# A change to a kernel

A Trainium2 kernel in Tile. Each change is traced through the code before it is run; then its result is given, and at the end why.

## The reference

~~~python
import jax, jax.numpy as jnp
from jax import lax
import numpy as np
D_MODEL = 1024
BATCH = 1
SEQ = 256
DEPTH = 1
DEC_BATCH = 1
DEC_SEQ = 1024
PAST_LEN = 128
N_GROUPS = 4
D_POOL = D_MODEL
D_CONV = D_MODEL
D_FNET = D_MODEL
G_POOL = D_POOL // N_GROUPS
G_FNET = D_FNET // N_GROUPS
POOL_WINDOWS = (2, 4, 8, 16)
CONV_WIDTH = 31
CONV_PAD = CONV_WIDTH // 2
D_FF = 4 * D_MODEL
D_PLE = 256
N_BRANCH = 3
D_IN = D_POOL + 2 * D_CONV + D_FNET + N_BRANCH * D_MODEL
SPLITS = (D_POOL, D_POOL + 2 * D_CONV, D_POOL + 2 * D_CONV + D_FNET)
EPS = 1e-6
kernel_name = "hybrid_pool_conv_fourier_encoder"
def rmsnorm(x, g):
    xf = x.astype(jnp.float32)
    y = xf * lax.rsqrt(jnp.mean(xf * xf, axis=-1, keepdims=True) + EPS)
    return (y * g.astype(jnp.float32)).astype(x.dtype)
def layernorm(x, g, b):
    xf = x.astype(jnp.float32)
    mu = jnp.mean(xf, axis=-1, keepdims=True)
    xc = xf - mu
    var = jnp.mean(xc * xc, axis=-1, keepdims=True)
    y = xc * lax.rsqrt(var + EPS) * g.astype(jnp.float32) + b.astype(jnp.float32)
    return y.astype(x.dtype)
def pool_mixer(u, w, scale):
    B, S, _ = u.shape
    uf = u.astype(jnp.float32).reshape(B, S, N_GROUPS, G_POOL)
    c = jnp.concatenate([jnp.zeros((B, 1, N_GROUPS, G_POOL), jnp.float32),
                         jnp.cumsum(uf, axis=1)], axis=1)
    t = np.arange(S)
    means = []
    for gi, win in enumerate(POOL_WINDOWS):
        lo = np.maximum(t - win // 2, 0)
        hi = np.minimum(t + win // 2 - 1, S - 1)
        cnt = (hi - lo + 1).astype(np.float32)
        cg = c[:, :, gi, :]
        means.append((cg[:, hi + 1] - cg[:, lo]) / jnp.asarray(cnt)[None, :, None])
    pooled = (jnp.stack(means, axis=2) - uf).astype(u.dtype)
    y = jnp.einsum('bsgc,gcd->bsgd', pooled, w).reshape(B, S, D_MODEL)
    return y * scale
def conv_mixer(u2, conv_w, conv_b, ln_g, ln_b, w_out):
    a, g = jnp.split(u2, 2, axis=-1)
    v = a * jax.nn.sigmoid(g)
    v = lax.conv_general_dilated(v, conv_w[:, None, :], window_strides=(1,),
                                 padding=[(CONV_PAD, CONV_PAD)],
                                 dimension_numbers=('NWC', 'WIO', 'NWC'),
                                 feature_group_count=D_CONV) + conv_b
    v = jax.nn.silu(layernorm(v, ln_g, ln_b))
    return v @ w_out
def fnet_mixer(u, w):
    B, S, _ = u.shape
    uf = u.astype(jnp.float32).reshape(B, S, N_GROUPS, G_FNET)
    f = jnp.fft.fft2(uf, axes=(1, 3), norm='ortho').real.astype(u.dtype)
    return jnp.einsum('bsgc,gcd->bsgd', f, w).reshape(B, S, D_MODEL)
def trunk(x, p, norm_mix_g, w_in, b_gate, pool_w, pool_scale, conv_w, conv_b,
          conv_ln_g, conv_ln_b, conv_out_w, fnet_w, w_o, norm_ff_g, w_ff1, w_ff2,
          norm_ple_g, w_ple_gate, w_ple_proj, final_norm_g):
    h = x
    B, S, _ = x.shape
    for i in range(DEPTH):
        xn = rmsnorm(h, norm_mix_g[i])
        z = xn @ w_in[i]
        u_pool, u_conv, u_fnet, gate_pre = jnp.split(z, SPLITS, axis=-1)
        gates = jax.nn.sigmoid(gate_pre + b_gate[i]).reshape(B, S, N_BRANCH, D_MODEL)
        y_a = pool_mixer(u_pool, pool_w[i], pool_scale[i])
        y_b = conv_mixer(u_conv, conv_w[i], conv_b[i], conv_ln_g[i], conv_ln_b[i], conv_out_w[i])
        y_c = fnet_mixer(u_fnet, fnet_w[i])
        merged = gates[:, :, 0] * y_a + gates[:, :, 1] * y_b + gates[:, :, 2] * y_c
        h = h + merged @ w_o[i]
        hf = rmsnorm(h, norm_ff_g[i]) @ w_ff1[i]
        h = h + jnp.square(jax.nn.relu(hf)) @ w_ff2[i]
        pg = jax.nn.sigmoid(rmsnorm(h, norm_ple_g[i]) @ w_ple_gate[i])
        h = h + (p[i] @ w_ple_proj[i]) * pg
    return rmsnorm(h, final_norm_g)
def setup_inputs(seed: int = 0) -> dict:
    key = jax.random.key(seed)
    ks = jax.random.split(key, 24)
    def nrm(k, shape, scale):
        return jax.random.normal(k, shape, jnp.float32) * scale
    def gain(k, shape):
        return 1.0 + 0.02 * jax.random.normal(k, shape, jnp.float32)
    L, D = DEPTH, D_MODEL
    return {
        "x_prompt": nrm(ks[0], (BATCH, SEQ, D), 1.0),
        "x_sample": nrm(ks[1], (DEC_BATCH, DEC_SEQ, D), 1.0),
        "p_prompt": nrm(ks[2], (DEPTH, BATCH, SEQ, D_PLE), 1.0),
        "p_sample": nrm(ks[3], (DEPTH, DEC_BATCH, DEC_SEQ, D_PLE), 1.0),
        "norm_mix_g": gain(ks[4], (L, D)),
        "w_in": nrm(ks[5], (L, D, D_IN), D ** -0.5),
        "b_gate": nrm(ks[6], (L, N_BRANCH * D), 0.02),
        "pool_w": nrm(ks[7], (L, N_GROUPS, G_POOL, G_POOL), G_POOL ** -0.5),
        "pool_scale": gain(ks[8], (L, D)),
        "conv_w": nrm(ks[9], (L, CONV_WIDTH, D_CONV), CONV_WIDTH ** -0.5),
        "conv_b": nrm(ks[10], (L, D_CONV), 0.02),
        "conv_ln_g": gain(ks[11], (L, D_CONV)),
        "conv_ln_b": nrm(ks[12], (L, D_CONV), 0.02),
        "conv_out_w": nrm(ks[13], (L, D_CONV, D), D_CONV ** -0.5),
        "fnet_w": nrm(ks[14], (L, N_GROUPS, G_FNET, G_FNET), G_FNET ** -0.5),
        "w_o": nrm(ks[15], (L, D, D), D ** -0.5),
        "norm_ff_g": gain(ks[16], (L, D)),
        "w_ff1": nrm(ks[17], (L, D, D_FF), D ** -0.5),
        "w_ff2": nrm(ks[18], (L, D_FF, D), D_FF ** -0.5),
        "norm_ple_g": gain(ks[19], (L, D)),
        "w_ple_gate": nrm(ks[20], (L, D, D), D ** -0.5),
        "w_ple_proj": nrm(ks[21], (L, D_PLE, D), D_PLE ** -0.5),
        "final_norm_g": gain(ks[22], (D,)),
    }
def reference(x_prompt, x_sample, p_prompt, p_sample, norm_mix_g, w_in, b_gate, pool_w,
              pool_scale, conv_w, conv_b, conv_ln_g, conv_ln_b, conv_out_w, fnet_w, w_o,
              norm_ff_g, w_ff1, w_ff2, norm_ple_g, w_ple_gate, w_ple_proj, final_norm_g):
    y_prompt = trunk(x_prompt, p_prompt, norm_mix_g, w_in, b_gate, pool_w, pool_scale, conv_w,
                     conv_b, conv_ln_g, conv_ln_b, conv_out_w, fnet_w, w_o, norm_ff_g, w_ff1,
                     w_ff2, norm_ple_g, w_ple_gate, w_ple_proj, final_norm_g)
    y_sample = trunk(x_sample, p_sample, norm_mix_g, w_in, b_gate, pool_w, pool_scale, conv_w,
                     conv_b, conv_ln_g, conv_ln_b, conv_out_w, fnet_w, w_o, norm_ff_g, w_ff1,
                     w_ff2, norm_ple_g, w_ple_gate, w_ple_proj, final_norm_g)
    return (y_prompt, y_sample)
_first_inputs = setup_inputs
def setup_inputs(seed=0):
    import zlib
    import numpy as np
    out = dict(_first_inputs(seed))
    spreads = {}
    factors = {'norm_mix_g': 4.44,
     'b_gate': 8.0,
     'pool_scale': 63.68,
     'conv_b': 39.118,
     'conv_ln_g': 200.0,
     'conv_ln_b': 200.0,
     'norm_ff_g': 13.89,
     'norm_ple_g': 200.0,
     'final_norm_g': 22.523,
     'w_ple_gate': 25.136,
     'p_prompt': 8.0,
     'p_sample': 8.0,
     'w_ple_proj': 8.0}
    for name, (base, spread) in spreads.items():
        noise = np.random.default_rng([zlib.crc32(name.encode()), seed]).standard_normal(out[name].shape)
        drawn = base * np.exp(spread * noise) if base else spread * noise
        out[name] = __import__('jax').numpy.asarray(drawn.astype(out[name].dtype))
    for name, factor in factors.items():
        out[name] = (out[name] * factor).astype(out[name].dtype)
    return out
_narrow_inputs = setup_inputs
def setup_inputs(seed=0):
    out = dict(_narrow_inputs(seed))
    wider = {'conv_ln_g': 4.23,
     'conv_ln_b': 4.32,
     'fnet_w': 3.9,
     'norm_ple_g': 4.55,
     'final_norm_g': 3.19}
    for name, times in wider.items():
        mean = out[name].mean()
        out[name] = (mean + times * (out[name] - mean)).astype(out[name].dtype)
    return out
_drawn_inputs = setup_inputs
def setup_inputs(seed=0):
    import zlib
    import numpy as np
    out = dict(_drawn_inputs(seed))
    spreads = {}
    factors = {}
    for name, (base, spread) in spreads.items():
        noise = np.random.default_rng([zlib.crc32(name.encode()), seed]).standard_normal(out[name].shape)
        drawn = base * np.exp(spread * noise) if base else spread * noise
        out[name] = __import__('jax').numpy.asarray(drawn.astype(out[name].dtype))
    for name, factor in factors.items():
        out[name] = (out[name] * factor).astype(out[name].dtype)
    return out
~~~

## The kernel

This version passes the check below. Parts that the changes do not touch are left out, as marked.

~~~python
from collections import deque
import numpy as np
import concourse.bass as bass
import concourse.tile as tile
from concourse import mybir
F32 = mybir.dt.float32
F32R = mybir.dt.float32r
AF = mybir.ActivationFunctionType
ALU = mybir.AluOpType
P = 128
KT = 8
S = 1024
R = 256
T = S + R
SLOT = 1288
WIDE = 1328
GAP = 15
TAPS = 31
CW = S + GAP + R
NB = ((0, 512), (512, 512), (1024, 256))
EW, OW = 642, 638
EPS = 1e-6
V_GMIX, V_GFF, V_GPLE, V_GFIN, V_BG, V_PS, V_CB, V_LG, V_LB, V_CWT = 0, 8, 16, 24, 32, 56, 64, 72, 80, 88
NV = V_CWT + KT * TAPS
NEDGE = 4 * 40
NCONST = NV + P + 10 + 1 + NEDGE
class Weights:
    def __init__(self, nc, pool, units):
        self.nc, self.pool, self.units = nc, pool, units
        self.raw, self.split = {}, {}
        self.loaded = self.prepared = self.at = 0
    def load(self, upto):
        while self.loaded < min(upto, len(self.units)):
            i = self.loaded
            self.raw[i] = self.pool.tile([P, 1024], F32, tag="wr", bufs=2, name=f"wr{i}")
            self.nc.sync.dma_start(out=self.raw[i], in_=self.units[i][1])
            self.loaded += 1
    def load_into(self, tiles):
        for t in tiles:
            self.nc.sync.dma_start(out=t[:, :1024], in_=self.units[self.loaded][1])
            self.raw[self.loaded] = t[:, :1024]
            self.loaded += 1
    def prepare(self, upto):
        nc = self.nc
        while self.prepared < min(upto, len(self.units)):
            i = self.prepared
            self.load(i + 1)
            raw = self.raw.pop(i)
            eng = self.units[i][0]
            hi = self.pool.tile([P, 1024], F32R, tag="wh", bufs=3, name=f"wh{i}")
            lo = self.pool.tile([P, 1024], F32R, tag="wl", bufs=3, name=f"wl{i}")
            if eng in "dq":
                nc.vector.tensor_copy(out=hi, in_=raw)
            else:
                nc.scalar.activation(out=hi, in_=raw, func=AF.Copy)
            (nc.gpsimd if eng in "pq" else nc.vector).tensor_tensor(
                out=lo, in0=raw, in1=hi[:, :].bitcast(F32), op=ALU.subtract)
            self.split[i] = (hi, lo)
            self.prepared += 1
    def next(self, ahead=2, loads=3):
        i = self.at
        self.at += 1
        self.prepare(i + 1 + ahead)
        self.load(i + loads + ahead)
        return self.split.pop(i)
def trunk_tile(tc, nc, a):
    from contextlib import ExitStack
    with ExitStack() as ctx:
        _trunk(ctx, tc, nc, a)
def _trunk(ctx, tc, nc, a):
    cp = ctx.enter_context(tc.tile_pool(name="const", bufs=1))
    wp = ctx.enter_context(tc.tile_pool(name="wts", bufs=2))
    bp = ctx.enter_context(tc.tile_pool(name="big", bufs=1))
    dp = ctx.enter_context(tc.tile_pool(name="spill", bufs=1, space=bass.MemoryType.DRAM))
    pm = ctx.enter_context(tc.tile_pool(name="pm", bufs=2, space=bass.MemoryType.PSUM))
    pq = ctx.enter_context(tc.tile_pool(name="pq", bufs=2, space=bass.MemoryType.PSUM))
    ctx.enter_context(tc.manual_schedule(engines={mybir.EngineType.SP}))
    dve, act, pe, pool, sp = nc.vector, nc.scalar, nc.tensor, nc.gpsimd, nc.sync
    BUFS = dict(R=16, F=8, v=2, c=2, q=2, s=3)
    count = [0]
    def slot(tag, dt=F32, name="x"):
        count[0] += 1
        cols = WIDE if tag in "vc" else SLOT
        return bp.tile([P, cols], dt, tag=tag, bufs=BUFS[tag], name=f"{name}{count[0]}")
    def spill(cols, name):
        count[0] += 1
        return dp.tile([P, cols], F32, tag=f"{name}{count[0]}", name=f"d_{name}{count[0]}")
    def mm_psum():
        count[0] += 1
        return pm.tile([P, 1536], F32, tag="mm", name=f"mm{count[0]}")
    def sm_psum():
        count[0] += 1
        return pq.tile([P, 512], F32, tag="sm", name=f"sm{count[0]}")
    def f32(ap):
        return ap.bitcast(F32)
    cst = cp.tile([P, NCONST], F32, name="cst")
# ... lines 97 to 104 left out
    mean_col = cp.tile([P, 1], F32, name="mean_col")
    dve.memset(mean_col, 1.0 / 1024.0)
    def vec(base, i):
        return cst[:, base + i:base + i + 1]
    bg = deque()
    def pump(budget):
        while bg and budget > 0:
            try:
                budget -= next(bg[0])
            except StopIteration:
                bg.popleft()
    def drain():
        pump(1e9)
    def passes(ps, w, x, wc, xo, blocks, first, last):
        (wh, wl), (xh, xl) = w, x
        for n, (ww, xx) in enumerate(((wh, xh), (wh, xl), (wl, xh))):
            for po, xb, size in blocks:
                ins = pe.matmul(ps[:, po:po + size], ww[:, wc:wc + P], xx[:, xo + xb:xo + xb + size],
                                start=first and n == 0, stop=last and n == 2)
        return ins
    TB = tuple((b, b, n) for b, n in NB)
    def mtile(ps, w, xs, wcs, blocks=TB, xo=0, first=True, last=True):
        for j, (x, wc) in enumerate(zip(xs, wcs)):
            passes(ps, w, x, wc, xo, blocks, first and j == 0, last and j == len(xs) - 1)
    def split(src, tag, name, cols=T, lo_tag=None, eng=dve):
        hi = slot(tag, dt=F32R, name=name + "h")
        lo = slot(lo_tag or tag, dt=F32R, name=name + "l")
        act.activation(out=hi[:, :cols], in_=src[:, :cols], func=AF.Copy)
        eng.tensor_tensor(out=lo[:, :cols], in0=src[:, :cols], in1=f32(hi[:, :cols]), op=ALU.subtract)
        return hi, lo
    def token_rsqrt(ss, lo=0, hi=T):
        n = (hi - lo) // P
        pc = sm_psum()
        for j in range(n):
            pe.matmul(pc[:, j:j + 1], ss[:, lo + j * P:lo + (j + 1) * P], ones_col, start=True, stop=True)
        count[0] += 1
        c = cp.tile([P, 10], F32, tag="cmp", bufs=2, name=f"cmp{count[0]}")
        r = cp.tile([P, 10], F32, tag="cmr", bufs=2, name=f"cmr{count[0]}")
        dve.tensor_scalar(out=c[:, :n], in0=pc[:, :n], scalar1=1.0 / 1024.0, scalar2=EPS,
                          op0=ALU.mult, op1=ALU.add)
        pool.tensor_tensor(out=r[:, :n], in0=c[:, :n], in1=mhalf[:, :n], op=ALU.pow)
        return r
    def token_rows(r, dst, lo=0, hi=T, by_dma=True):
        n = (hi - lo) // P
        if by_dma:
            ps = sm_psum()
            pe.matmul(ps[:n, :P], r[:, :n], ident, start=True, stop=True)
            count[0] += 1
            rt = cp.tile([10, P], F32, tag="cmt", bufs=1, name=f"cmt{count[0]}")
            act.activation(out=rt[:n, :], in_=ps[:n, :P], func=AF.Copy)
            d = dp.tile([1, T], F32, tag=f"rt{count[0]}", name=f"d_rt{count[0]}")
            sp.dma_start(out=d[:, lo:hi].rearrange("o (j p) -> (o j) p", p=P), in_=rt[:n, :])
            sp.dma_start(out=dst[:, lo:hi], in_=d[:, lo:hi].to_broadcast([P, hi - lo]))
            return
        for j0 in range(0, n, 4):
            ps = sm_psum()
            m = min(4, n - j0)
            for j in range(m):
                pe.matmul(ps[:, j * P:(j + 1) * P], r[:, j0 + j:j0 + j + 1].to_broadcast([P, P]), ident,
                          start=True, stop=True)
            act.activation(out=dst[:, lo + j0 * P:lo + (j0 + m) * P], in_=ps[:, :m * P], func=AF.Copy)
    def token_stat(ss, dst, by_dma=True):
        token_rows(token_rsqrt(ss), dst, by_dma=by_dma)
    def stat_steps(ss, dst, k0, k1):
        r = []
        return {k0: lambda: r.append(token_rsqrt(ss)), k1: lambda: token_rows(r[0], dst)}
    w_in = a["w_in"]
    folded = [spill(1024, "wf") for _ in range(8)]
    pool_in = [spill(2048, "wp") for _ in range(4)]
    w_fold = a["w_fold"]
    units = [("d", a["w_proj"][0]), ("d", a["w_proj"][1]), ("d", a["w_fnet"][0]), ("d", w_fold[6]), ("p", w_fold[7])]
    units += [("d", a["w_fnet"][1])] + [("p", w_fold[i]) for i in (4, 5, 2, 3, 0, 1)]
    units += [("p", pool_in[g][:, n * 1024:(n + 1) * 1024]) for g in (3, 2, 1, 0) for n in (1, 0)]
    units += [("a", w_in[24]), ("a", w_in[25])]
    units += [("a", folded[g]) for g in range(4)]
    units += [("a", a["w_sp"])]
    units += [("a", folded[4 + g]) for g in range(4)]
    for i in range(8):
        units += [("p", w_in[8 + i]), ("p", w_in[i])]
        if i < 7:
            units += [("p", w_in[26 + 2 * i]), ("p", w_in[27 + 2 * i])]
    units += [("p", w_in[40 + i]) for i in range(8)]
    units += [("d", a["w_conv"][i]) for i in range(8)]
    units += [("d", a["w_o"][i]) for i in range(8)]
    for j in range(8):
        units += [("d", a["w_ff1"][4 * j + i]) for i in range(4)]
        units += [("d", a["w_ff2"][4 * j + i]) for i in range(4)]
    units += [("q", a["w_gate"][i]) for i in range(8)] + [("p", a["w_gate"][i]) for i in range(5)]
    def row_tile(name):
        count[0] += 1
        return cp.tile([P, T], F32, tag="rb", bufs=1, name=f"{name}_{count[0]}")
    W = Weights(nc, wp, units)
    K8 = [k * P for k in range(KT)]
    pt = []
    for k in range(2):
        t = slot("q", name="pT")
        sp.dma_start(out=t[:, :T], in_=a["pT"][k])
        pt.append(t)
        W.load(k + 1)
    F = []
    for k in range(KT):
        t = slot("F", name="xT")
        sp.dma_start(out=t[:, :T], in_=a["xT"][k])
        F.append(t)
    sp.dma_start(out=cst, in_=a["cst"])
    W.load(3)
    rb = row_tile("rb")
    proj_d = spill(8 * T, "proj")
    ph, mw_d, X = [], [], []
    ss = slot("c", name="ss")
    def square(k):
        if k == 0:
            act.activation(out=ss[:, :T], in_=F[k][:, :T], func=AF.Square)
        else:
            sq = slot("v", name="sq")
            act.activation(out=sq[:, :T], in_=F[k][:, :T], func=AF.Square)
            dve.tensor_tensor(out=ss[:, :T], in0=ss[:, :T], in1=sq[:, :T], op=ALU.add)
    def proj(ps, w, i, k):
        passes(ps, w, ph[k], k * 512 + (i % 4) * P, 0, TB, k == 0, k == 1)
    def proj_out(i, ps):
        st = slot("R" if i < 5 else "s", name="prj")
        act.activation(out=st[:, :T], in_=ps[:, :T], func=AF.Copy)
        pool.dma_start(out=proj_d[:, i * T:(i + 1) * T], in_=st[:, :T])
    def channel_map(g, w, pm_, ps_):
        b = (g % 2) * 512
        for h in range(2):
            for k in range(2):
                co = h * 256 + k * P
                for n, (cw, ww) in enumerate(((co, w[0]), (co, w[1]), (co + 512, w[0]))):
                    pe.matmul(pm_[:, h * 256:(h + 1) * 256], ct[:, cw:cw + P], ww[:, b + k * 256:b + (k + 1) * 256],
                              start=k == 0 and n == 0, stop=k == 1 and n == 2)
        for k in range(2):
            for n in range(2):
                pe.matmul(ps_, ct[:, 1027 - g:1027 - g + P], w[n][:, b + k * 256:b + (k + 1) * 256],
                          start=k == 0 and n == 0, stop=k == 1 and n == 1)
        return pm_, ps_
    def channel_map_out(g, pm_, ps_):
        t = slot("cv"[g % 2], dt=F32R, name="mw")
        for src, h, l, n in ((pm_[:, :512], t[:, :512], t[:, 512:1024], 512),
                             (ps_[:4], mid[0][:4, g * 256:(g + 1) * 256], mid[1][:4, g * 256:(g + 1) * 256], 256)):
            act.activation(out=h, in_=src, func=AF.Copy)
            dve.tensor_tensor(out=l, in0=src, in1=f32(h), op=ALU.subtract)
        md = spill(1024, "mw")
        act.dma_start(out=md, in_=f32(t[:, :1024]))
        mw_d.append(md)
    def xn_scale(k):
        dve.scalar_tensor_tensor(out=F[k][:, :T], in0=F[k][:, :T], scalar=vec(V_GMIX, k), in1=rb,
                                 op0=ALU.mult, op1=ALU.mult)
    def pool_raw(b):
        t = slot("s", name="wpr")
        sp.dma_start(out=t[:, :1024], in_=a["w_pool"][b])
        return t
    def pool_split(raw, eng):
        hi, lo = slot("R", dt=F32R, name="wph"), slot("R", dt=F32R, name="wpl")
        if eng is dve:
            dve.tensor_copy(out=hi[:, :1024], in_=raw[:, :1024])
        else:
            act.activation(out=hi[:, :1024], in_=raw[:, :1024], func=AF.Copy)
        eng.tensor_tensor(out=lo[:, :1024], in0=raw[:, :1024], in1=f32(hi[:, :1024]), op=ALU.subtract)
        return hi, lo
    def fold_step(g, h, eng):
        w, m = W.next(0, 3), wp[g // 2]
        ps = mm_psum()
        b = (g % 2) * 512
        for k in range(4):
            for c in range(2):
                for n, (x, y) in enumerate(((0, 0), (0, 1), (1, 0))):
                    pe.matmul(ps[:, k * 256:(k + 1) * 256], w[x][:, c * 512 + k * P:c * 512 + (k + 1) * P],
                              m[y][:, b + c * 256:b + (c + 1) * 256], start=c == 0 and n == 0, stop=c == 1 and n == 2)
        st = slot("s", name="wf")
        out = st[:, :1024].rearrange("p (n k j) -> p k n j", n=2, k=4)
        src = ps[:, :1024].rearrange("p (k n j) -> p k n j", n=2, k=4)
        if eng is dve:
            dve.tensor_copy(out=out, in_=src)
        else:
            act.activation(out=out, in_=src, func=AF.Copy)
        pool.dma_start(out=pool_in[g].rearrange("p (n x) -> p n x", n=2)[:, :, h * 512:(h + 1) * 512],
                       in_=st[:, :1024].rearrange("p (n x) -> p n x", n=2))
    def map_step(g, w):
        channel_map_out(g, *channel_map(g, w, sm_psum(), sm_psum()[:, :256]))
    xnh = []
    def xn_hi(k):
        hi = slot("R", dt=F32R, name="xnh")
        xnh.append(hi)
        return act.activation(out=hi[:, :T], in_=F[k][:, :T], func=AF.Copy)
    def xn_lo(k, eng=dve):
        lo = slot("R", dt=F32R, name="xnl")
        ins = eng.tensor_tensor(out=lo[:, :T], in0=F[k][:, :T], in1=f32(xnh[k][:, :T]), op=ALU.subtract)
        X.append((xnh[k], lo))
        return ins
    E = mybir.EngineType
    with tc.manual_schedule(engines={E.PE, E.DVE, E.Activation}):
        for k in range(2):
            hi, lo = slot("R", dt=F32R, name="ph"), slot("R", dt=F32R, name="pl")
            act.activation(out=hi[:, :T], in_=pt[k][:, :T], func=AF.Copy)
            if k == 0:
                W.prepare(1)
            dve.tensor_tensor(out=lo[:, :T], in0=pt[k][:, :T], in1=f32(hi[:, :T]), op=ALU.subtract)
            ph.append((hi, lo))
        W.prepare(2)
        w = W.next(0, 1)
        pss = [mm_psum(), mm_psum()]
        for k in range(2):
            (wh, wl), (xh, xl) = w, ph[k]
            three = (wh, xh), (wl, xh), (wh, xl)
            for j, n in ((j, n) for j in range(3) for n in range(2)) if k == 0 else (
                    (j, n) for n in range(2) for j in range(3)):
                    ww, xx = three[j]
                    wc = k * 512 + n * P
                    for po, xb, size in TB:
                        pe.matmul(pss[n][:, po:po + size], ww[:, wc:wc + P], xx[:, xb:xb + size],
                                  start=k == 0 and j == 0, stop=k == 1 and j == 2)
        square(0)
        square(1)
        proj_out(0, pss[0])
        square(2)
        proj_out(1, pss[1])
        square(3)
        ct = slot("R", dt=F32R, name="ct")
        pool.dma_start(out=ct[:, :1156], in_=a["dft"][5][:, :1156])
        def proj_tile(i):
            ps = mm_psum()
            proj(ps, w, i, 0)
            proj(ps, w, i, 1)
            return ps
        proj_out(2, proj_tile(2))
        square(4)
        square(5)
        proj_out(3, proj_tile(3))
        wpr = pool_raw(1)
        w = W.next(0, 2)
        ps = proj_tile(4)
        square(6)
        square(7)
        proj_out(4, ps)
        W.prepare(3)
        W.load(4)
        ps = proj_tile(5)
        r = token_rsqrt(ss)
        proj_out(5, ps)
        wp = {1: pool_split(wpr, dve)}
        W.prepare(4)
        W.load(5)
        ps = proj_tile(6)
        token_rows(r, rb)
        proj_out(6, ps)
        ps = proj_tile(7)
        proj_out(7, ps)
        W.prepare(5)
        mid = [slot("q", dt=F32R, name="mid") for _ in range(2)]
        wf = W.next(0, 3)
        map_step(0, wf)
        fold_step(3, 0, act)
        map_step(1, wf)
        W.prepare(6)
        wpr = pool_raw(0)
        xn_scale(0)
        xn_hi(0)
        xn_scale(1)
        fold_step(3, 1, dve)
        xn_lo(0)
        wf = W.next(0, 3)
        W.prepare(7)
        map_step(2, wf)
        xn_hi(1)
        fold_step(2, 0, act)
        W.prepare(8)
        wp[0] = pool_split(wpr, pool)
        xn_scale(2)
        map_step(3, wf)
        xn_hi(2)
        xn_lo(1)
        fold_step(2, 1, dve)
        W.prepare(9)
        xn_scale(3)
        xn_hi(3)
        xn_lo(2)
        fold_step(1, 0, act)
        W.prepare(10)
        xn_scale(4)
        xn_lo(3, pool)
        xn_hi(4)
        fold_step(1, 1, dve)
        W.prepare(11)
        xn_lo(4)
        xn_scale(5)
        xn_hi(5)
        fold_step(0, 0, act)
        W.prepare(12)
        xn_lo(5)
        xn_scale(6)
        xn_hi(6)
        fold_step(0, 1, act)
        W.prepare(13)
        xn_lo(6)
        xn_scale(7)
        last = xn_hi(7), xn_lo(7)
        wu = [W.next(0, 2), W.next(0, 3)]
        pss_u = [mm_psum(), mm_psum()]
        for k in range(10):
            for n in range(2):
                j = k - 2 * n
                if 0 <= j < KT:
                    passes(pss_u[n], wu[n], X[j], K8[j], 0, TB, j == 0, j == KT - 1)
    msp_d = dp.tile([12, 1024], F32, tag="msp", name="d_msp")
    for n, t in enumerate((mid[0], mid[1], mid[0])):
        act.dma_start(out=msp_d[4 * n:4 * n + 4, :], in_=f32(t[:4, :1024]))
    def fold(k):
        x = F[k]
        t = slot("s", name="fold")
        act.activation(out=t[:, 0:513:512], in_=x[:, 0:513:512], func=AF.Copy)
        dve.tensor_tensor(out=t[:, 1:512], in0=x[:, 1:512], in1=x[:, 1023:512:-1], op=ALU.add)
        yield .62
        dve.tensor_tensor(out=t[:, 513:1024], in0=x[:, 1:512], in1=x[:, 1023:512:-1], op=ALU.subtract)
        yield .62
        dve.tensor_tensor(out=x[:, 513:640], in0=x[:, 1025:1152], in1=x[:, 1279:1152:-1], op=ALU.add)
        dve.tensor_tensor(out=x[:, 642:769], in0=x[:, 1025:1152], in1=x[:, 1279:1152:-1], op=ALU.subtract)
        act.activation(out=x[:, 512:642:129], in_=x[:, 1024:1153:128], func=AF.Copy)
        act.activation(out=x[:, 640:641], in_=t[:, 256:257], func=AF.Copy)
        yield .4
        dve.tensor_tensor(out=x[:, 0:256], in0=t[:, 0:256], in1=t[:, 512:256:-1], op=ALU.add)
        dve.tensor_tensor(out=x[:, 256:512], in0=t[:, 0:256], in1=t[:, 512:256:-1], op=ALU.subtract)
        yield .67
        dve.tensor_tensor(out=x[:, 769:1024], in0=t[:, 513:768], in1=t[:, 1023:768:-1], op=ALU.subtract)
        dve.tensor_tensor(out=x[:, 1024:1280], in0=t[:, 513:769], in1=t[:, 1023:767:-1], op=ALU.add)
        yield .67
    pooled_d = [None] * 8
    def pooled(i, u):
        win = 1 + i // 2
        e = edge[:, (win - 1) * 40:win * 40]
        s, lo, hi = u, 0, 1304
        bufs = [slot("c", name="w1"), slot("c", name="w2")]
        for n in range(win):
            h = (0, 1, 2, 4)[n]
            d = bufs[n % 2]
            if n == 0:
                lo += 1
# ... lines 442 to 447 left out
        for c0, c1, e0 in ((8, 16, 0), (1024, 1048, 8), (1288, 1296, 32)):
            dve.tensor_tensor(out=s[:, c0:c1], in0=s[:, c0:c1], in1=e[:, e0:e0 + c1 - c0], op=ALU.mult)
        r = bufs[win % 2]
        for c0, n, o0 in ((8, S, 0), (1040, R, S)):
            dve.scalar_tensor_tensor(out=r[:, o0:o0 + n], in0=s[:, c0:c0 + n], scalar=1.0 / (1 << win),
                                     in1=u[:, c0:c0 + n], op0=ALU.mult, op1=ALU.subtract)
        pooled_d[i] = spill(T, "pl")
        act.dma_start(out=pooled_d[i], in_=r[:, :T])
        yield 1.8
    def pair(xs, blocks=TB, between=()):
        between = dict(between)
        ws = [W.next(), W.next(1)]
        pss = [mm_psum(), mm_psum()]
        for k in range(len(xs) + 2):
# ... lines 462 to 470 left out
    def single():
        w = W.next()
        ps = mm_psum()
        for j in range(KT):
            ins = passes(ps, w, X[j], K8[j], 0, TB, j == 0, j == KT - 1)
            if j in inside:
                with tc.issue_after(ins.ins):
                    inside.pop(j)()
        return ps
    def up_evac(i, ps):
        u = slot("v", name="up")
        for c0, c1 in ((0, 8), (1032, 1040), (1296, 1304)):
            pool.memset(u[:, c0:c1], 0.0)
        act.activation(out=u[:, 8:1032], in_=ps[:, :S], func=AF.Copy)
        act.activation(out=u[:, 1040:1296], in_=ps[:, S:T], func=AF.Copy)
        return u
    gate_d = []
    def gate(i):
        ps = single()
        st = slot("s", name="gt")
        act.activation(out=st[:, :T], in_=ps[:, :T], func=AF.Sigmoid, bias=vec(V_BG, i))
        d = spill(T, "gate")
        act.dma_start(out=d, in_=st[:, :T])
        gate_d.append(d)
    Z = []
    def zsplit(k):
        Z.append(split(F[k], "svcqFFFF"[k], "z", lo_tag="svcqFFFs"[k]))
        yield 1.4
    def fold_weights(g):
        p, m = slot("s", name="wf"), slot("s", name="wf")
        act.dma_start(out=p[:, :1024], in_=w_in[16 + 2 * g])
        act.dma_start(out=m[:, :1024], in_=w_in[17 + 2 * g])
        t = row_tile("wf")
        dve.tensor_tensor(out=t[:, :1024], in0=p[:, :1024], in1=m[:, :1024], op=ALU.add)
        yield 1.14
        dve.tensor_tensor(out=m[:, :1024], in0=p[:, :1024], in1=m[:, :1024], op=ALU.subtract)
        act.dma_start(out=folded[g], in_=t[:, :1024])
        act.dma_start(out=folded[4 + g], in_=m[:, :1024])
        yield 1.14
    fold_q = [fold(k) for k in range(KT)]
    for i, ps in enumerate(pss_u):
        bg.append(pooled(7 - i, up_evac(i, ps)))
        bg.append(fold_q.pop(0))
    with tc.issue_after(last[0].ins), tc.issue_after(last[1].ins):
        pump(12)
    for i in range(2, 8):
        ps = single()
        u = up_evac(i, ps)
        bg.append(pooled(7 - i, u))
        bg.append(fold_q.pop(0))
        if i < 6:
            bg.append(fold_weights(i - 2))
        with tc.issue_after(last[0].ins), tc.issue_after(last[1].ins):
            pump(13)
    bg.extend(zsplit(k) for k in range(KT - 1))
    for i in range(2):
        gate(i)
        pump(13)
    bg.append(zsplit(KT - 1))
    drain()
    EB = ((0, 0, 322), (512, 322, 320))
    OB = ((0, 0, 320), (512, 320, 318))
    u_d = {}
    def u_evac(key, ps, blocks, cols):
        st = slot("F", dt=F32R, name="u")
        for po, xo, n in blocks:
            act.activation(out=st[:, xo:xo + n], in_=ps[:, po:po + n], func=AF.Copy)
            dve.tensor_tensor(out=st[:, cols + xo:cols + xo + n], in0=ps[:, po:po + n],
                              in1=f32(st[:, xo:xo + n]), op=ALU.subtract)
        if key == ("e", "sp"):
            d = dp.tile([12, EW], F32, tag="usp", name="d_usp")
            for r, c0 in enumerate((0, 0, cols)):
                act.dma_start(out=d[4 * r:4 * r + 4, :], in_=f32(st[:4, c0:c0 + cols]))
        else:
            d = spill(2 * cols, "u")
            act.dma_start(out=d, in_=f32(st[:, :2 * cols]))
        u_d[key] = d
    for g in (0, 1, 2, 3, "sp"):
        w = W.next()
        ps = mm_psum()
        mtile(ps, w, Z, K8, EB)
        u_evac(("e", g), ps, EB, EW)
    for g in range(4):
        w = W.next()
        ps = mm_psum()
        mtile(ps, w, Z, K8, OB, xo=EW)
        u_evac(("o", g), ps, OB, OW)
    C = [None] * 8
    lsum = []
    def conv(i, v):
# ... lines 561 to 564 left out
        yield .9
        dve.tensor_scalar(out=acc[1][:, :CW], in0=v[:, 1:1 + CW], scalar1=wt(1), scalar2=None, op0=ALU.mult)
        yield .9
        for tap in range(2, TAPS):
# ... lines 569 to 577 left out
        if i == 0:
            t = slot("q", name="lsum")
            lsum.append(t)
            act.activation(out=t[:, :T], in_=c[:, :T], func=AF.Copy)
        else:
            t = lsum[0]
# ... lines 584 to 586 left out
    def swish_splits():
        while free and waiting:
            SW.append(split(C[waiting.popleft()], "R", "sw"))
            yield 1.4
    def layernorm():
        t = lsum[0]
        mu = slot("v", name="mu")
        def mean():
            for b, n in NB:
                ps = sm_psum()
                pe.matmul(ps[:, :n], mean_col.to_broadcast([P, P]), t[:, b:b + n], start=True, stop=True)
                act.activation(out=mu[:, b:b + n], in_=ps[:, :n], func=AF.Copy)
        inside[6] = mean
        yield 1e9
        ss = slot("v", name="lss")
        for i in range(8):
            c = C[i]
            dve.tensor_tensor(out=c[:, :T], in0=c[:, :T], in1=mu[:, :T], op=ALU.subtract)
            yield 1.4
            if i == 0:
# ... lines 607 to 616 left out
        for i in range(8):
# ... lines 618 to 624 left out
            yield 1.4
            waiting.append(i)
            yield from swish_splits()
    for i in range(8):
# ... lines 629 to 634 left out
        for c0 in (0, GAP + S, GAP + S + GAP + R):
            pool.memset(v[:, c0:c0 + GAP], 0.0)
        dve.tensor_tensor(out=v[:, GAP:GAP + S], in0=pa[:, :S], in1=sg[:, :S], op=ALU.mult)
        dve.tensor_tensor(out=v[:, 2 * GAP + S:2 * GAP + T], in0=pa[:, S:T], in1=sg[:, S:T], op=ALU.mult)
        bg.append(conv(i, v))
        pump(12)
        for n in range(2 if i < 7 else 0):
            gate(2 + 2 * i + n)
            pump(13.5)
    bg.append(layernorm())
    for i in range(16, 24):
        gate(i)
        if i == 23:
            free.append(True)
            bg.appendleft(swish_splits())
        pump(13.5)
    drain()
    def reload(d, tag="s", name="rl", cols=T, dt=F32):
        t = slot(tag, dt=dt, name=name)
        (pool if dt == F32R else sp).dma_start(out=t[:, :cols], in_=d)
        return t
    X = SW
    M = [None] * 8
    D = [None] * 6
    def dft_load(i, tag):
        D[i] = slot(tag, dt=F32R, name="dft")
        pool.dma_start(out=D[i], in_=a["dft"][i])
    def contribute(m, gt, product):
        if M[m] is None:
            M[m] = slot("F", name="m")
            product(M[m])
        else:
            product(gt)
            dve.tensor_tensor(out=M[m][:, :T], in0=M[m][:, :T], in1=gt[:, :T], op=ALU.add)
    def conv_out(m, ps, gt):
        contribute(m, gt, lambda d: dve.tensor_tensor(
            out=d[:, :T], in0=ps[:, :T], in1=gt[:, :T], op=ALU.mult))
    def pool_out(m, r, gt):
        contribute(m, gt, lambda d: dve.scalar_tensor_tensor(
            out=d[:, :T], in0=r[:, :T], scalar=vec(V_PS, m), in1=gt[:, :T], op0=ALU.mult, op1=ALU.mult))
    MW, UP = {}, {}
    def m_load(g):
        t = MW[g] = slot("v", dt=F32R, name="mw")
        pool.dma_start(out=t[:, :1024], in_=mw_d[g])
        pool.dma_start(out=t[:12, 1024:1280], in_=msp_d[:, g * 256:(g + 1) * 256])
    def u_load(g):
        UP[g] = (reload(u_d[("e", g)], "c", "ue", 2 * EW, F32R), reload(u_d[("o", g)], "c", "uo", 2 * OW, F32R))
    def usp_load():
        nonlocal usp
        usp = slot("R", dt=F32R, name="usp")
        pool.dma_start(out=usp[:12, :EW], in_=u_d[("e", "sp")])
    usp = None
    PAIRS = ((("e", 0), ("e", 128)), (("e", 256), ("e", 384)), (("e", 512), ("e", 514)),
             (("o", 127), ("o", 254)), (("o", 382), ("o", 510)), (("o", 0),))
    evac = []
    def channel_dft(g, loc):
# ... lines 691 to 693 left out
        for j, pair in enumerate(PAIRS):
            ps = sm_psum()
            if j < 5:
                pt_.append(slot("R", dt=F32R, name="pp"))
            for q, (par, c0) in enumerate(pair):
                out = ps[:, q * 256:(q + 1) * 256]
# ... lines 700 to 716 left out
    def gate_add(keep=0):
        while len(gated) > keep:
            m, y, gt = gated.pop(0)
            if m > 4:
                dve.tensor_tensor(out=y[:, :T], in0=y[:, :T], in1=gt[:, :T], op=ALU.mult)
            dve.tensor_tensor(out=M[m][:, :T], in0=M[m][:, :T], in1=y[:, :T], op=ALU.add)
# ... lines 723 to 727 left out
            def tab(i, o0, n):
                return D[i][:, o0:o0 + n], D[i + 1][:, o0:o0 + n]
            def terms(out, *ts):
                for j, (key, (hi, lo)) in enumerate(ts):
                    (th, oh), (tl, ol) = loc[key]
                    seq = [(th, oh, hi), (tl, ol, hi)]
                    if lo is not None:
                        seq.append((th, oh, lo))
                    for n, (t, off, c) in enumerate(seq):
                        pe.matmul(out, t[:, off + ct * P:off + (ct + 1) * P], c,
                                  start=j == 0 and n == 0, stop=j == len(ts) - 1 and n == len(seq) - 1)
# ... lines 739 to 766 left out
    def step_load(kind, m):
        if kind == "conv":
            return reload(gate_d[8 + m], "s", "gt")
        return reload(pooled_d[m], "vc"[m % 2], "pl"), reload(gate_d[m], "q", "gt")
# ... lines 771 to 792 left out
    X = []
    with tc.manual_schedule(engines={mybir.EngineType.PE}):
        next(first)
        for _ in first:
# ... lines 797 to 819 left out
    H = [None] * 8
    ss = None
    def square_sum(i, ss, h, lo=0, hi=T, tag="v", sq_tag="q"):
        if ss is None:
            ss = slot(tag, name="hss")
            act.activation(out=ss[:, lo:hi], in_=h[:, lo:hi], func=AF.Square)
        else:
            sq = slot(sq_tag, name="hsq")
            act.activation(out=sq[:, lo:hi], in_=h[:, lo:hi], func=AF.Square)
            dve.tensor_tensor(out=ss[:, lo:hi], in0=ss[:, lo:hi], in1=sq[:, lo:hi], op=ALU.add)
        return ss
    def scaled_split(h, g, name):
        hi = slot("R", dt=F32R, name=name + "h")
        lo = slot("R", dt=F32R, name=name + "l")
        act.activation(out=hi[:, :T], in_=h[:, :T], func=AF.Copy, scale=g)
        dve.scalar_tensor_tensor(out=lo[:, :T], in0=h[:, :T], scalar=g, in1=f32(hi[:, :T]),
                                 op0=ALU.mult, op1=ALU.subtract)
        return hi, lo
    def h_evac(i, ps):
        nonlocal ss
        x = reload(a["xT"][i])
        H[i] = slot("F", name="h")
        dve.tensor_tensor(out=H[i][:, :T], in0=ps[:, :T], in1=x[:, :T], op=ALU.add)
        ss = square_sum(i, ss, H[i])
    for i, ps in enumerate(pair(X)):
# ... lines 845 to 847 left out
    X = [scaled_split(H[k], vec(V_GFF, k), "hn") for k in range(KT)]
# ... lines 849 to 851 left out
    XP = []
# ... lines 853 to 923 left out
    with tc.manual_schedule(engines={E.PE, E.DVE, E.Activation, E.Pool}):
# ... lines 925 to 930 left out
        def quarter(t, n):
            return t[:, (n % 4) * R:(n % 4 + 1) * R]
        def gate_a(n):
            t = quarter(tk, n)
            dve.tensor_tensor(out=t, in0=pss[n][:, :R], in1=rb2[:, S:T], op=ALU.mult)
            act.activation(out=t, in_=t, func=AF.Sigmoid)
        def gate_b(n):
            i = order[n]
            t = quarter(tk, n)
            h = H[i][:, S:T]
            dve.tensor_tensor(out=t, in0=t, in1=quarter(pj2[i // 4], i), op=ALU.mult)
            dve.tensor_tensor(out=h, in0=h, in1=t, op=ALU.add)
        def gate_c(n, eng):
            i = order[n]
            h = H[i][:, S:T]
            sq = wk[:, (1 + n % 4) * R:(2 + n % 4) * R] if n else fs2
            act.activation(out=sq, in_=h, func=AF.Square)
            if n:
                eng.tensor_tensor(out=fs2, in0=fs2, in1=sq, op=ALU.add)
            act.activation(out=quarter(hy[i // 4], i), in_=h, func=AF.Copy, scale=vec(V_GFIN, i))
        def out_first(i, eng):
            y = H[i][:, :S]
            if eng is dve:
                dve.scalar_tensor_tensor(out=y, in0=y, scalar=vec(V_GFIN, i), in1=rb[:, :S],
                                         op0=ALU.mult, op1=ALU.mult)
            else:
                eng.tensor_tensor(out=y, in0=y, in1=rb[:, :S], op=ALU.mult)
            sp.dma_start(out=a["yT"][i][:, :S], in_=y)
# ... lines 959 to 1008 left out
def _round12(x):
    m, e = np.frexp(x.astype(np.float32).astype(np.float64))
    return np.ldexp(np.round(m * 4096.0) / 4096.0, e).astype(np.float32)
def _dft_tables():
    t = np.zeros((6, P, SLOT), np.float64)
    lo = np.zeros((6, P, SLOT), bool)
    s = np.arange(P)[:, None].astype(np.float64)
    pi = np.pi
    def put(i, o, v):
        t[i, :, o:o + v.shape[1]] = v
# ... lines 1019 to 1048 left out
    hi = _round12(t)
# ... lines 1050 to 1061 left out
        def factor(size, t):
            cnt = min(t + h - 1, size - 1) - max(t - h, 0) + 1
            return win / cnt
# ... lines 1065 to 1072 left out
    def unit(w, m):
        return w.reshape(KT, P, m, P).transpose(2, 1, 0, 3).reshape(m, P, KT * P)
# ... lines 1075 to 1078 left out
    wf = w[:, 3 * 1024:4 * 1024]
    cols = []
# ... lines 1081 to 1096 left out
    for name, src in (("w_pool", i["pool_w"][0]), ("w_fnet", i["fnet_w"][0])):
        out[name] = src.reshape(2, 2, 2, P, 256).transpose(0, 3, 1, 2, 4).reshape(2, P, 1024)
    def cols_of(v, n):
        return v.reshape(n, P).T
# ... lines 1101 to 1109 left out
def kernel(**inputs):
    import concourse.bacc as bacc
    from concourse.bass_utils import run_bass_kernel_spmd
    arrays = _layout({k: np.asarray(v) for k, v in inputs.items()})
    nc = bacc.Bacc("TRN2", target_bir_lowering=False, num_devices=1)
    aps = {k: nc.dram_tensor(f"in_{k}", v.shape, F32, kind="ExternalInput").ap() for k, v in arrays.items()}
    aps["yT"] = nc.dram_tensor("out_yT", (KT, P, T), F32, kind="ExternalOutput").ap()
    with tile.TileContext(nc) as tc:
        trunk_tile(tc, nc, aps)
    res = run_bass_kernel_spmd(nc, [{f"in_{k}": v for k, v in arrays.items()}], core_ids=[0])
    y = res.results[0]["out_yT"].reshape(1024, T)
    return (np.ascontiguousarray(y[:, S:].T).reshape(1, R, 1024), np.ascontiguousarray(y[:, :S].T).reshape(1, S, 1024))
~~~

## The check

Each version is built for the chip and then run in the instruction-level simulator with its race detector on. The run must end, and the outputs must be finite and agree with the reference within bounds. A version can fail by a data race, a semaphore race, a deadlock, NaN or inf, wrong values, a read of memory that it has not written, or a refusal by the build. The simulator fills memory that was never written with NaN and refuses most reads of bytes that still belong to an earlier tile. Tile gives a tile its slot at its first write; tiles of one tag take their slots in the order in which the code first writes them, while other ready work may be reordered; a deadlock over slots is found when the kernel is built.

## Change 1, to the kernel above

~~~diff
--- before.py
+++ after.py
@@ -32,14 +32,20 @@
     def load(self, upto):
         while self.loaded < min(upto, len(self.units)):
             i = self.loaded
-            self.raw[i] = self.pool.tile([P, 1024], F32, tag="wr", bufs=2, name=f"wr{i}")
-            self.nc.sync.dma_start(out=self.raw[i], in_=self.units[i][1])
+            if self.units[i][1] is not None:
+                self.raw[i] = self.pool.tile([P, 1024], F32, tag="wr", bufs=2, name=f"wr{i}")
+                self.nc.sync.dma_start(out=self.raw[i], in_=self.units[i][1])
             self.loaded += 1
     def load_into(self, tiles):
         for t in tiles:
             self.nc.sync.dma_start(out=t[:, :1024], in_=self.units[self.loaded][1])
             self.raw[self.loaded] = t[:, :1024]
             self.loaded += 1
+    def operands(self):
+        i = self.prepared
+        self.prepared += 1
+        self.split[i] = tuple(self.pool.tile([P, 1024], F32R, tag=t, bufs=3, name=f"{t}{i}") for t in ("wh", "wl"))
+        return self.split[i]
     def prepare(self, upto):
         nc = self.nc
         while self.prepared < min(upto, len(self.units)):
@@ -47,16 +53,13 @@
             self.load(i + 1)
             raw = self.raw.pop(i)
             eng = self.units[i][0]
-            hi = self.pool.tile([P, 1024], F32R, tag="wh", bufs=3, name=f"wh{i}")
-            lo = self.pool.tile([P, 1024], F32R, tag="wl", bufs=3, name=f"wl{i}")
+            hi, lo = self.operands()
             if eng in "dq":
                 nc.vector.tensor_copy(out=hi, in_=raw)
             else:
                 nc.scalar.activation(out=hi, in_=raw, func=AF.Copy)
             (nc.gpsimd if eng in "pq" else nc.vector).tensor_tensor(
                 out=lo, in0=raw, in1=hi[:, :].bitcast(F32), op=ALU.subtract)
-            self.split[i] = (hi, lo)
-            self.prepared += 1
     def next(self, ahead=2, loads=3):
         i = self.at
         self.at += 1
@@ -170,11 +173,11 @@
         return {k0: lambda: r.append(token_rsqrt(ss)), k1: lambda: token_rows(r[0], dst)}
     w_in = a["w_in"]
     folded = [spill(1024, "wf") for _ in range(8)]
-    pool_in = [spill(2048, "wp") for _ in range(4)]
+    pool_in = [spill(2048, "wp") for _ in range(3)]
     w_fold = a["w_fold"]
-    units = [("d", a["w_proj"][0]), ("d", a["w_proj"][1]), ("d", a["w_fnet"][0]), ("d", w_fold[6]), ("p", w_fold[7])]
-    units += [("d", a["w_fnet"][1])] + [("p", w_fold[i]) for i in (4, 5, 2, 3, 0, 1)]
-    units += [("p", pool_in[g][:, n * 1024:(n + 1) * 1024]) for g in (3, 2, 1, 0) for n in (1, 0)]
+    units = [("d", a["w_proj"][0]), ("d", a["w_proj"][1]), ("d", a["w_fnet"][0]), ("d", w_fold[0]), ("d", w_fold[1])]
+    units += [("d", a["w_fnet"][1])] + [("p", w_fold[i]) for i in range(2, 8)] + [(None, None)] * 2
+    units += [("p", pool_in[g][:, n * 1024:(n + 1) * 1024]) for g in (2, 1, 0) for n in (1, 0)]
     units += [("a", w_in[24]), ("a", w_in[25])]
     units += [("a", folded[g]) for g in range(4)]
     units += [("a", a["w_sp"])]
@@ -195,6 +198,10 @@
         return cp.tile([P, T], F32, tag="rb", bufs=1, name=f"{name}_{count[0]}")
     W = Weights(nc, wp, units)
     K8 = [k * P for k in range(KT)]
+    def pool_raw(b, tag):
+        t = slot(tag, name="wpr")
+        sp.dma_start(out=t[:, :1024], in_=a["w_pool"][b])
+        return t
     pt = []
     for k in range(2):
         t = slot("q", name="pT")
@@ -207,7 +214,8 @@
         sp.dma_start(out=t[:, :T], in_=a["xT"][k])
         F.append(t)
     sp.dma_start(out=cst, in_=a["cst"])
-    W.load(3)
+    wpr = pool_raw(0, "s")
+    W.load(4)
     rb = row_tile("rb")
     proj_d = spill(8 * T, "proj")
     ph, mw_d, X = [], [], []
@@ -245,15 +253,11 @@
             act.activation(out=h, in_=src, func=AF.Copy)
             dve.tensor_tensor(out=l, in0=src, in1=f32(h), op=ALU.subtract)
         md = spill(1024, "mw")
-        act.dma_start(out=md, in_=f32(t[:, :1024]))
+        sp.dma_start(out=md, in_=f32(t[:, :1024]))
         mw_d.append(md)
     def xn_scale(k):
         dve.scalar_tensor_tensor(out=F[k][:, :T], in0=F[k][:, :T], scalar=vec(V_GMIX, k), in1=rb,
                                  op0=ALU.mult, op1=ALU.mult)
-    def pool_raw(b):
-        t = slot("s", name="wpr")
-        sp.dma_start(out=t[:, :1024], in_=a["w_pool"][b])
-        return t
     def pool_split(raw, eng):
         hi, lo = slot("R", dt=F32R, name="wph"), slot("R", dt=F32R, name="wpl")
         if eng is dve:
@@ -262,8 +266,9 @@
             act.activation(out=hi[:, :1024], in_=raw[:, :1024], func=AF.Copy)
         eng.tensor_tensor(out=lo[:, :1024], in0=raw[:, :1024], in1=f32(hi[:, :1024]), op=ALU.subtract)
         return hi, lo
-    def fold_step(g, h, eng):
-        w, m = W.next(0, 3), wp[g // 2]
+    first_u = []
+    def fold_step(g, h, eng=act):
+        w, m = W.next(0, 1), wp[g // 2]
         ps = mm_psum()
         b = (g % 2) * 512
         for k in range(4):
@@ -271,15 +276,24 @@
                 for n, (x, y) in enumerate(((0, 0), (0, 1), (1, 0))):
                     pe.matmul(ps[:, k * 256:(k + 1) * 256], w[x][:, c * 512 + k * P:c * 512 + (k + 1) * P],
                               m[y][:, b + c * 256:b + (c + 1) * 256], start=c == 0 and n == 0, stop=c == 1 and n == 2)
+        src = ps[:, :1024].rearrange("p (k n j) -> p n k j", n=2, k=4)
+        cols = slice(h * 512, (h + 1) * 512)
+        if g == 3:
+            if h == 0:
+                first_u.extend((W.operands(), W.operands()))
+            for n in range(2):
+                hi, lo = (t[:, cols].rearrange("p (k j) -> p k j", k=4) for t in first_u[1 - n])
+                act.activation(out=hi, in_=src[:, n], func=AF.Copy)
+                dve.tensor_tensor(out=lo, in0=src[:, n], in1=f32(hi), op=ALU.subtract)
+            return
         st = slot("s", name="wf")
-        out = st[:, :1024].rearrange("p (n k j) -> p k n j", n=2, k=4)
-        src = ps[:, :1024].rearrange("p (k n j) -> p k n j", n=2, k=4)
+        out = st[:, :1024].rearrange("p (n k j) -> p n k j", n=2, k=4)
         if eng is dve:
             dve.tensor_copy(out=out, in_=src)
         else:
             act.activation(out=out, in_=src, func=AF.Copy)
-        pool.dma_start(out=pool_in[g].rearrange("p (n x) -> p n x", n=2)[:, :, h * 512:(h + 1) * 512],
-                       in_=st[:, :1024].rearrange("p (n x) -> p n x", n=2))
+        sp.dma_start(out=pool_in[g].rearrange("p (n x) -> p n x", n=2)[:, :, cols],
+                     in_=st[:, :1024].rearrange("p (n x) -> p n x", n=2))
     def map_step(g, w):
         channel_map_out(g, *channel_map(g, w, sm_psum(), sm_psum()[:, :256]))
     xnh = []
@@ -322,6 +336,7 @@
         square(3)
         ct = slot("R", dt=F32R, name="ct")
         pool.dma_start(out=ct[:, :1156], in_=a["dft"][5][:, :1156])
+        W.load_into([slot("R", name="wr") for _ in range(2)])
         def proj_tile(i):
             ps = mm_psum()
             proj(ps, w, i, 0)
@@ -331,20 +346,20 @@
         square(4)
         square(5)
         proj_out(3, proj_tile(3))
-        wpr = pool_raw(1)
-        w = W.next(0, 2)
+        w = W.next(0, 0)
         ps = proj_tile(4)
         square(6)
         square(7)
         proj_out(4, ps)
         W.prepare(3)
-        W.load(4)
+        W.load(7)
+        wp = [pool_split(wpr, dve)]
+        wpr = pool_raw(1, "v")
+        W.prepare(4)
+        W.load(8)
         ps = proj_tile(5)
         r = token_rsqrt(ss)
         proj_out(5, ps)
-        wp = {1: pool_split(wpr, dve)}
-        W.prepare(4)
-        W.load(5)
         ps = proj_tile(6)
         token_rows(r, rb)
         proj_out(6, ps)
@@ -352,54 +367,57 @@
         proj_out(7, ps)
         W.prepare(5)
         mid = [slot("q", dt=F32R, name="mid") for _ in range(2)]
-        wf = W.next(0, 3)
+        wf = W.next(0, 1)
         map_step(0, wf)
-        fold_step(3, 0, act)
+        fold_step(0, 0)
         map_step(1, wf)
-        W.prepare(6)
-        wpr = pool_raw(0)
+        W.prepare(7)
+        W.load(9)
+        fold_step(0, 1)
         xn_scale(0)
         xn_hi(0)
+        W.prepare(8)
+        W.load(10)
+        wp.append(pool_split(wpr, pool))
+        wf = W.next(0, 1)
+        map_step(2, wf)
+        xn_lo(0)
+        fold_step(1, 0)
         xn_scale(1)
-        fold_step(3, 1, dve)
-        xn_lo(0)
-        wf = W.next(0, 3)
-        W.prepare(7)
-        map_step(2, wf)
+        map_step(3, wf)
         xn_hi(1)
-        fold_step(2, 0, act)
-        W.prepare(8)
-        wp[0] = pool_split(wpr, pool)
+        W.prepare(9)
+        W.load(11)
+        xn_lo(1)
         xn_scale(2)
-        map_step(3, wf)
+        fold_step(1, 1, dve)
+        W.prepare(10)
+        W.load(12)
         xn_hi(2)
-        xn_lo(1)
+        xn_lo(2)
+        xn_scale(3)
+        fold_step(2, 0)
+        W.prepare(11)
+        xn_hi(3)
+        xn_lo(3)
         fold_step(2, 1, dve)
-        W.prepare(9)
-        xn_scale(3)
-        xn_hi(3)
-        xn_lo(2)
-        fold_step(1, 0, act)
-        W.prepare(10)
+        W.prepare(12)
+        W.load(16)
         xn_scale(4)
-        xn_lo(3, pool)
         xn_hi(4)
-        fold_step(1, 1, dve)
-        W.prepare(11)
-        xn_lo(4)
+        fold_step(3, 0)
+        xn_lo(4, pool)
         xn_scale(5)
+        fold_step(3, 1)
         xn_hi(5)
-        fold_step(0, 0, act)
-        W.prepare(12)
+        W.prepare(15)
         xn_lo(5)
         xn_scale(6)
         xn_hi(6)
-        fold_step(0, 1, act)
-        W.prepare(13)
-        xn_lo(6)
+        xn_lo(6, pool)
         xn_scale(7)
         last = xn_hi(7), xn_lo(7)
-        wu = [W.next(0, 2), W.next(0, 3)]
+        wu = [W.next(0, 3), W.next(0, 3)]
         pss_u = [mm_psum(), mm_psum()]
         for k in range(10):
             for n in range(2):
~~~

### Trace

1. The diff in order.
 - `load` skips a unit whose source is None but still counts it. New `operands()` makes the `wh`/`wl` pair and advances `prepared`; `prepare` uses it.
 - `pool_in` shrinks to 3. Units are reordered: `w_fold[0..7]`, two `(None, None)`, then `pool_in` for g 2, 1, 0.
 - `pool_raw(b, tag)` moves up; `w_pool[0]` is loaded early into "s", and `W.load(3)` becomes `W.load(4)`.
 - The `md` spill and the fold spill move to SP.
 - `fold_step` for g=3 writes `first_u` directly from PSUM.
 - Two "R" slots take raw units via `load_into`. The main sequence is reordered, with new `prepare`/`load` numbers.

2. Unit numbering. Old: 12 units, then 8 `pool_in`. New: 3+2+1+6 = 12, plus 2 None, plus 6 `pool_in` = 20. Later indices do not shift. Index: 0,1 proj; 2 fnet0; 3,4 fold 0,1; 5 fnet1; 6..11 fold 2..7; 12,13 None; 14.. `pool_in[2]`.

3. Does each `W.next` return the right unit? `at` runs: 0 and 1 proj, 2 `wf`, 3 fold_step(0,0), 4 (0,1), 5 `wf`, 6 (1,0), 7 (1,1), 8 (2,0), 9 (2,1), 10 (3,0), 11 (3,1), 12 and 13 `wu`. Each fold (g,h) meets `w_fold[2g+h]`, the old pairing (6,7 went with g=3). `map_step(2)` and `(3)` use unit 5, `(0)` and `(1)` unit 2. `wp[0]` comes from `w_pool[0]`, and `wp.append` supplies index 1 before fold_step(2,0).

4. Can `prepare` reach a None unit and fail on `raw.pop(12)`? `W.prepare(12)` leaves `prepared` = 12. The next call is fold_step(3,0) with `W.next(0, 1)`, at=10, so `prepare(11)`: nothing. Then `W.operands()` twice makes it 14, storing `split[12]` and `split[13]`. fold_step(3,1) calls `prepare(12)`: nothing. `W.prepare(15)` does unit 14 only. The None entries are never popped.

5. Raw loads. `load(1)`, `load(2)`: units 0,1 in the two `wr` slots. `load(4)`: unit 2 waits for `prepare(1)`, unit 3 for `prepare(2)`. SP is in code order, so is anything behind them needed by those prepares? They need raw 0 and 1, issued earlier. `pt`, xT, `cst` and `wpr` also precede. With `loaded`=4, `load_into` takes units 4 and 5 into R. `load(7)`: unit 6 after `prepare(3)` frees unit 2. `load(8)`: 7 after `prepare(4)`. `load(9)`: 8 after `prepare(7)` reads 6. `load(10)`, `(11)`, `(12)`: 9, 10, 11 after `prepare(8)`, `(9)`, `(10)`. `load(16)`: 12,13 skipped, 14 and 15 after `prepare(11)` and `(12)`. Every freeing prepare is coded before the load or, for units 2 and 3, depends on nothing later on SP.

6. `wh`/`wl`, three slots each. Unit 3 needs 0 free (proj_tile(3) earlier). Unit 4 needs 1: `prepare(5)` follows proj_tile(7). Units 5 and 6 in `prepare(7)` need 2 and 3: map_step(1) and fold_step(0,0) precede. Unit 7 needs 4: fold_step(0,1) precedes. Unit 8 comes after map_step(3). Unit 9 comes after fold_step(1,1), 10 after (2,0), 11 after (2,1).

7. The tight place is fold_step(3,0): units 10 and 11 are held, then 13 and 12. The loop has n=0 first, writing `first_u[1]` (unit 13): it takes the slot left by unit 9. Unit 12 then needs unit 10, whose last read is the matmul block just above, already feeding `ps`. Live set: 11, 12, 13. Unit 14 needs 11, last read in fold_step(3,1), before `W.prepare(15)`. Does ACT wait on something behind itself? No: only on PE work coded earlier. No cycle.

8. R slots, 16. First writes: 4 ph/pl, prj0, prj1, ct, wr, wr, prj2, prj3, prj4, wp0 pair = 14; xnh0 15; wp1 pair 16, 17; then the other fifteen xn tiles, 32 in all. The 17th needs one free: ph/pl ended at proj_tile(7). At hi7/lo7 the fourteen other xn tiles are live, making exactly 16. The rest must be gone: ct after map_step(3), wr after `prepare(7)`, wp0 after fold_step(1,1), wp1 after fold_step(3,1), prj after their stores. All are coded earlier.

9. Tags s, v, c. s: wpr, prj5, prj6, prj7, then fold stagings; wpr ends in the DVE `pool_split`, which waits only for its load and R slots. v: seven `sq`, then wpr(1), mw1, mw3; wpr takes a freed sq slot, mw1 the other, and mw3 follows the Pool split and the mw1 spill. c: ss, mw0, mw2; ss ended at `token_rsqrt`. SP order between these holds only stores whose data come from earlier code, so no wait points forward.

10. Layout of the direct path. Old: ps column k·256+n·128+j went to `pool_in` column n·1024+h·512+k·128+j. New st uses "p n k j" on both sides: the same map. For g=3, n goes to `first_u[1 - n]`, columns h·512+k·128+j. Old units came n=1 first, so `wu[0]` must hold n=1: `first_u[0]`, agreed. Both h halves are written before `wu` is read, covering 0..1023. Unwritten bytes? None.

11. Operand legality. ACT reads PSUM and writes F32R in SBUF; DVE subtract has one PSUM input (`src[:, n]`) and one SBUF input, within the one-PSUM-input rule in the Trainium skill's PSUM page. The SP DMAs move F32 to F32 without a cast, which the Trainium skill's DMA page allows on SP; `md` uses `f32(t...)`. The Pool `xn_lo(4, pool)` and `(6, pool)` touch SBUF only.

12. DRAM read after write: unit 14 reads `pool_in[2]`, both on SP now. The DMA page says one queue does not order a later read after an earlier write. `pool_in` is a pool tile, so the access is tracked and a semaphore wait is emitted; both halves are written (folds (2,0), (2,1)) before `load(16)` in code. Units 16..19 read `pool_in[1]` and `[0]`, spilled earlier still.

13. X order: `xn_lo` runs k = 0..7 in order, each after its `xn_hi` and `xn_scale`; `last` still holds two instructions. After `wu`, `at`=14 and `single()` prepares 15 and 16, whose slots come free after the paired passes. `_layout` is partly left out; `w_fold` indexing is unchanged.

14. No fault was found. The riskiest access is the write of `first_u` into the three `wh`/`wl` slots while unit 11 waits; it closes by fold_step(3,0)'s own matmuls being the last read of unit 10. The forecast is a pass, with remaining doubt over slot deadlock.

Verdict before the run: it passes the check (chance of passing: 87 in 100).

### Result

The version passed the check.

## Why change 1 passed

A near version produced NaN or inf:

~~~text
NonfiniteError: d_wp11_87 has 65536 nan elements, 50%
~~~

From that version to this one:

~~~diff
--- before.py
+++ after.py
@@ -399,5 +399,4 @@
         fold_step(2, 0)
         W.prepare(11)
-        W.load(15)
         xn_hi(3)
         xn_lo(3)
~~~

The weakest place is the load of unit 14, `pool_in[2][:, 1024:2048]`, a DRAM tile which the kernel itself fills. Each `fold_step(2, h)` stores only the columns `slice(h * 512, (h + 1) * 512)` of both 1024-column parts, so a whole unit exists only after `fold_step(2, 0)` and `fold_step(2, 1)`. In the passing version `W.load(12)` stops short of it, and `W.load(16)`, which passes over the None units 12 and 13, stands after `fold_step(2, 1, dve)` and `W.prepare(12)`.

The near version had `W.load(15)` between the two folds, after `W.prepare(11)`. It loaded unit 14 when only h=0 was stored. Tracked dependencies order a read behind writes that the code has already made; a later write can only be held back behind the read. So 128 × 512 = 65536 elements of the 128 × 1024 read were NaN, the 50% in the message. The name fits: eight `folded` spills take counts 1 to 8, so `pool_in[2]` is `d_wp11`.

The deciding rule comes from the code order and the check's NaN fill; the message confirms it.

On a chip. No chip run of this version is shown, and a pass in the simulator leaves that open.

The trace in hindsight. The forecast was right. Step 12 decided it: "both halves are written (folds (2,0), (2,1)) before `load(16)` in code", which is exactly the order the near version broke. One sentence is false: step 9 says that the SP order holds "only stores", but the `W.load` units, `load_into`, `pool_raw(1, "v")` and the read-back in `token_rows` are SP loads in the same stretch. It still closes no cycle, since their sources and slots also come from earlier code or, for units 2 and 3, the slots come from prepares that depend on nothing later on SP, as step 5 checks for the units. Recounted and correct: 32 R first writes with 16 live at the end, units 14 and 15 for `pool_in[2]`, and the three `wh`/`wl` slots holding 11, 12 and 13 in step 7. Step 14 names the `first_u` slots as the riskiest access; the pass settles that doubt about slot deadlock, in the builder and simulator.

To carry over. When prefetch counts are moved over a list that includes DRAM tiles the kernel fills itself, check for each load call which unit it reaches, and that every store making up that unit stands earlier in the code.
